# Reordering of the first DMA loads, a separate semaphore for the vector constants, and a later place for the decay-parameter set-up on the Scalar engine

A Trainium2 kernel in raw Bass, reviewed for correctness before it was run.

## The reference

~~~python
import jax, jax.numpy as jnp
from jax import lax
import numpy as np
D_MODEL = 1024
BATCH = 1
SEQ = 256
DEPTH = 1
DEC_BATCH = 1
DEC_SEQ = 2048
PAST_LEN = 128
MIX_POOL = D_MODEL // 4
MIX_LRU = D_MODEL // 2
MIX_CONV = D_MODEL // 4
MIX_WIDTH = MIX_POOL + MIX_LRU + MIX_CONV
IN_COLS = MIX_POOL + 2 * MIX_LRU + 2 * MIX_CONV
POOL_WINDOWS = (2, 4, 8, 16)
POOL_GROUPS = len(POOL_WINDOWS)
POOL_GROUP_WIDTH = MIX_POOL // POOL_GROUPS
LRU_HEADS = 8
LRU_HEAD_DIM = MIX_LRU // LRU_HEADS
LRU_CONV_WIDTH = 4
RG_C = 8.0
CONV_WIDTH = 31
CONV_GROUPS = 4
N_EXPERTS = 16
CAPACITY_FACTOR = 2
D_FF_EXPERT = 11 * D_MODEL // 8
RMS_EPS = 1e-6
GN_EPS = 1e-5
kernel_name = 'hybrid_pool_rglru_conformer_ec_encoder'
def rmsnorm(x, g):
    x32 = x.astype(jnp.float32)
    y = x32 * lax.rsqrt(jnp.mean(x32 * x32, axis=-1, keepdims=True) + RMS_EPS)
    return (y * g.astype(jnp.float32)).astype(x.dtype)
def group_norm(x, g, b, groups):
    B, S, C = x.shape
    x32 = x.astype(jnp.float32).reshape(B, S, groups, C // groups)
    mu = jnp.mean(x32, axis=-1, keepdims=True)
    var = jnp.mean(jnp.square(x32 - mu), axis=-1, keepdims=True)
    y = ((x32 - mu) * lax.rsqrt(var + GN_EPS)).reshape(B, S, C)
    return (y * g.astype(jnp.float32) + b.astype(jnp.float32)).astype(x.dtype)
def depthwise_conv(x, w, b, pad_lo, pad_hi):
    k, c = w.shape
    y = lax.conv_general_dilated(x, w.reshape(k, 1, c).astype(x.dtype), window_strides=(1,),
                                 padding=[(pad_lo, pad_hi)], dimension_numbers=('NWC', 'WIO', 'NWC'),
                                 feature_group_count=c)
    return y + b.astype(x.dtype)
def pool_mixer(u, w, scale):
    B, S, C = u.shape
    u32 = u.astype(jnp.float32)
    cs = jnp.concatenate([jnp.zeros((B, 1, C), jnp.float32), jnp.cumsum(u32, axis=1)], axis=1)
    pos = jnp.arange(S)
    outs = []
    for g, win in enumerate(POOL_WINDOWS):
        lo_c, hi_c = g * POOL_GROUP_WIDTH, (g + 1) * POOL_GROUP_WIDTH
        lo = jnp.clip(pos - win // 2, 0, S)
        hi = jnp.clip(pos + win // 2, 0, S)
        csg = cs[:, :, lo_c:hi_c]
        mean = (csg[:, hi] - csg[:, lo]) / (hi - lo).astype(jnp.float32)[None, :, None]
        outs.append(mean - u32[:, :, lo_c:hi_c])
    d = jnp.stack(outs, axis=2).astype(u.dtype)
    y = jnp.einsum('bsgi,gij->bsgj', d, w).reshape(B, S, C)
    return y * scale
def _linear_combine(left, right):
    a1, b1 = left
    a2, b2 = right
    return a1 * a2, a2 * b1 + b2
def rg_lru(u, wa, ba, wx, bx, lam, reverse):
    B, S, C = u.shape
    uh = u.reshape(B, S, LRU_HEADS, LRU_HEAD_DIM)
    r = jax.nn.sigmoid(jnp.einsum('bshi,hij->bshj', uh, wa).reshape(B, S, C) + ba)
    i = jax.nn.sigmoid(jnp.einsum('bshi,hij->bshj', uh, wx).reshape(B, S, C) + bx)
    log_a = -RG_C * r.astype(jnp.float32) * jax.nn.softplus(-lam.astype(jnp.float32))
    a = jnp.exp(log_a)
    b = jnp.sqrt(-jnp.expm1(2.0 * log_a)) * (i * u).astype(jnp.float32)
    _, h = lax.associative_scan(_linear_combine, (a, b), reverse=reverse, axis=1)
    return h.astype(u.dtype)
def conformer_conv(u, dw_w, dw_b, gn_g, gn_b, pw_w, pw_b):
    a, g = jnp.split(u, 2, axis=-1)
    v = a * jax.nn.sigmoid(g)
    v = depthwise_conv(v, dw_w, dw_b, CONV_WIDTH // 2, CONV_WIDTH // 2)
    v = jax.nn.silu(group_norm(v, gn_g, gn_b, CONV_GROUPS))
    return v @ pw_w + pw_b
def expert_choice_ffn(x, router_w, wg, wu, wd):
    B, S, D = x.shape
    n = B * S
    xt = x.reshape(n, D)
    aff = jax.nn.softmax((xt @ router_w).astype(jnp.float32), axis=-1)
    cap = max(1, CAPACITY_FACTOR * n // N_EXPERTS)
    gate, idx = lax.top_k(aff.T, cap)
    xe = xt[idx]
    h = jax.nn.silu(jnp.einsum('ecd,edf->ecf', xe, wg)) * jnp.einsum('ecd,edf->ecf', xe, wu)
    ye = jnp.einsum('ecf,efd->ecd', h, wd) * gate[..., None].astype(x.dtype)
    out = jnp.zeros((n, D), x.dtype).at[idx.reshape(-1)].add(ye.reshape(-1, D))
    return out.reshape(B, S, D)
def encoder_trunk(x, norm1_g, w_in, pool_w, pool_scale, lru_conv_w, lru_conv_b, lru_wa, lru_ba,
                  lru_wx, lru_bx, lru_lambda, conv_dw_w, conv_dw_b, conv_gn_g, conv_gn_b, conv_pw_w,
                  conv_pw_b, w_out, norm2_g, router_w, exp_w_gate, exp_w_up, exp_w_down, final_g):
    o1 = MIX_POOL
    o2 = o1 + MIX_LRU
    o3 = o2 + MIX_LRU
    for l in range(DEPTH):
        h = rmsnorm(x, norm1_g[l])
        z = h @ w_in[l]
        u_pool, u_lru, u_gate, u_conv = z[..., :o1], z[..., o1:o2], z[..., o2:o3], z[..., o3:]
        y_pool = pool_mixer(u_pool, pool_w[l], pool_scale[l])
        c = depthwise_conv(u_lru, lru_conv_w[l], lru_conv_b[l], LRU_CONV_WIDTH // 2, LRU_CONV_WIDTH // 2 - 1)
        y_fwd = rg_lru(c, lru_wa[l, 0], lru_ba[l, 0], lru_wx[l, 0], lru_bx[l, 0], lru_lambda[l, 0], False)
        y_bwd = rg_lru(c, lru_wa[l, 1], lru_ba[l, 1], lru_wx[l, 1], lru_bx[l, 1], lru_lambda[l, 1], True)
        y_lru = (y_fwd + y_bwd) * jax.nn.gelu(u_gate)
        y_conv = conformer_conv(u_conv, conv_dw_w[l], conv_dw_b[l], conv_gn_g[l], conv_gn_b[l],
                                conv_pw_w[l], conv_pw_b[l])
        x = x + jnp.concatenate([y_pool, y_lru, y_conv], axis=-1) @ w_out[l]
        x = x + expert_choice_ffn(rmsnorm(x, norm2_g[l]), router_w[l], exp_w_gate[l], exp_w_up[l], exp_w_down[l])
    return rmsnorm(x, final_g)
def setup_inputs(seed: int = 0) -> dict:
    key = jax.random.key(seed)
    ks = jax.random.split(key, 32)
    def nrm(k, shape, scale):
        return jax.random.normal(k, shape, jnp.float32) * scale
    a0 = jax.random.uniform(ks[13], (DEPTH, 2, MIX_LRU), jnp.float32, minval=0.9, maxval=0.999)
    lru_lambda = -jnp.log(jnp.expm1(-jnp.log(a0) / RG_C))
    return {
        'x_prompt': nrm(ks[0], (BATCH, SEQ, D_MODEL), 1.0),
        'x_sample': nrm(ks[1], (DEC_BATCH, DEC_SEQ, D_MODEL), 1.0),
        'norm1_g': 1.0 + nrm(ks[2], (DEPTH, D_MODEL), 0.05),
        'w_in': nrm(ks[3], (DEPTH, D_MODEL, IN_COLS), D_MODEL ** -0.5),
        'pool_w': nrm(ks[4], (DEPTH, POOL_GROUPS, POOL_GROUP_WIDTH, POOL_GROUP_WIDTH), POOL_GROUP_WIDTH ** -0.5),
        'pool_scale': 1.0 + nrm(ks[5], (DEPTH, MIX_POOL), 0.1),
        'lru_conv_w': nrm(ks[6], (DEPTH, LRU_CONV_WIDTH, MIX_LRU), LRU_CONV_WIDTH ** -0.5),
        'lru_conv_b': nrm(ks[7], (DEPTH, MIX_LRU), 0.02),
        'lru_wa': nrm(ks[8], (DEPTH, 2, LRU_HEADS, LRU_HEAD_DIM, LRU_HEAD_DIM), LRU_HEAD_DIM ** -0.5),
        'lru_ba': nrm(ks[9], (DEPTH, 2, MIX_LRU), 0.1),
        'lru_wx': nrm(ks[10], (DEPTH, 2, LRU_HEADS, LRU_HEAD_DIM, LRU_HEAD_DIM), LRU_HEAD_DIM ** -0.5),
        'lru_bx': nrm(ks[11], (DEPTH, 2, MIX_LRU), 0.1),
        'lru_lambda': lru_lambda,
        'conv_dw_w': nrm(ks[14], (DEPTH, CONV_WIDTH, MIX_CONV), CONV_WIDTH ** -0.5),
        'conv_dw_b': nrm(ks[15], (DEPTH, MIX_CONV), 0.02),
        'conv_gn_g': 1.0 + nrm(ks[16], (DEPTH, MIX_CONV), 0.05),
        'conv_gn_b': nrm(ks[17], (DEPTH, MIX_CONV), 0.02),
        'conv_pw_w': nrm(ks[18], (DEPTH, MIX_CONV, MIX_CONV), MIX_CONV ** -0.5),
        'conv_pw_b': nrm(ks[19], (DEPTH, MIX_CONV), 0.02),
        'w_out': nrm(ks[20], (DEPTH, MIX_WIDTH, D_MODEL), MIX_WIDTH ** -0.5),
        'norm2_g': 1.0 + nrm(ks[21], (DEPTH, D_MODEL), 0.05),
        'router_w': nrm(ks[22], (DEPTH, D_MODEL, N_EXPERTS), D_MODEL ** -0.5),
        'exp_w_gate': nrm(ks[23], (DEPTH, N_EXPERTS, D_MODEL, D_FF_EXPERT), D_MODEL ** -0.5),
        'exp_w_up': nrm(ks[24], (DEPTH, N_EXPERTS, D_MODEL, D_FF_EXPERT), D_MODEL ** -0.5),
        'exp_w_down': nrm(ks[25], (DEPTH, N_EXPERTS, D_FF_EXPERT, D_MODEL), D_FF_EXPERT ** -0.5),
        'final_g': 1.0 + nrm(ks[26], (D_MODEL,), 0.05),
    }
def reference(x_prompt, x_sample, norm1_g, w_in, pool_w, pool_scale, lru_conv_w, lru_conv_b, lru_wa,
              lru_ba, lru_wx, lru_bx, lru_lambda, conv_dw_w, conv_dw_b, conv_gn_g, conv_gn_b, conv_pw_w,
              conv_pw_b, w_out, norm2_g, router_w, exp_w_gate, exp_w_up, exp_w_down, final_g):
    weights = (norm1_g, w_in, pool_w, pool_scale, lru_conv_w, lru_conv_b, lru_wa, lru_ba, lru_wx, lru_bx,
               lru_lambda, conv_dw_w, conv_dw_b, conv_gn_g, conv_gn_b, conv_pw_w, conv_pw_b, w_out,
               norm2_g, router_w, exp_w_gate, exp_w_up, exp_w_down, final_g)
    y_prompt = encoder_trunk(x_prompt, *weights)
    y_sample = encoder_trunk(x_sample, *weights)
    return (y_prompt, y_sample)
_drawn_inputs = setup_inputs
def setup_inputs(seed=0):
    import zlib
    import numpy as np
    out = dict(_drawn_inputs(seed))
    spreads = {}
    factors = {'lru_ba': 4.298,
     'lru_bx': 3.808,
     'conv_dw_b': 4.917,
     'conv_gn_g': 2.748,
     'conv_gn_b': 7.018,
     'conv_pw_b': 6.141,
     'norm2_g': 2.762}
    for name, (base, spread) in spreads.items():
        noise = np.random.default_rng([zlib.crc32(name.encode()), seed]).standard_normal(out[name].shape)
        drawn = base * np.exp(spread * noise) if base else spread * noise
        out[name] = __import__('jax').numpy.asarray(drawn.astype(out[name].dtype))
    for name, factor in factors.items():
        out[name] = (out[name] * factor).astype(out[name].dtype)
    return out
~~~

## The kernel before

This version passed the check below.

Parts that the change does not touch are left out, as marked.

~~~python
from contextlib import ExitStack
import concourse.bass as bass
from concourse import mybir
F32 = mybir.dt.float32
F32R = mybir.dt.float32r
BF16 = mybir.dt.bfloat16
I32 = mybir.dt.int32
ALU = mybir.AluOpType
ACT = mybir.ActivationFunctionType
AX = mybir.AxisListType
P = 128
D = 1024
KD = D // P
SAMPLE, PROMPT = 2048, 256
T = SAMPLE + PROMPT
NT = T // P
ST = SAMPLE // P
PTL = PROMPT // P
E = 16
FF = 11 * D // 8
KF = FF // P
CAP_S = 2 * SAMPLE // E
CAP_P = 2 * PROMPT // E
SLOTS = CAP_S + CAP_P
NLRU = 4
RMS_EPS = 1e-6
GN_EPS = 1e-5
PAD = 16
ROW = PAD + SAMPLE + PAD + PROMPT + PAD
LO, HI = PAD, ROW - PAD
SEQ = [(PAD, SAMPLE), (PAD + SAMPLE + PAD, PROMPT)]
SEG = [(512 * s, PAD + 512 * s, 512) for s in range(SAMPLE // 512)] + [(SAMPLE, SEQ[1][0], PROMPT)]
NS = len(SEG)
C_IDENT, C_MEAN, C_TRI, C_ONES, C_SAME, C_IOTA = 0, 128, 256, 384, 512, 640
C_ID = 896
C_EDGE = C_ID + 2 * NT
C_INVW = C_EDGE + 32
C_CAP = C_INVW + 2
C_PART = C_CAP + 2 * E
C_N = C_PART + 2
V_DW = 0
V_DWB = V_DW + 62
V_GNG = V_DWB + 2
V_GNB = V_GNG + 2
V_PWB = V_GNB + 2
V_PSC = V_PWB + 2
V_LRU = V_PSC + 2
L_CW, L_CB, L_BA, L_BX, L_LAM, L_N = 0, 4, 5, 7, 9, 11
V_N = V_LRU + NLRU * L_N
RAW, SPLIT = 6, 5
AHEAD = SPLIT - 1
CHUNKS = 2 * KF + KD
PER_SLOT = CHUNKS // RAW
PARTS = P // CAP_P
LATE = 4 * (3 * NT * E + 2 * 2 * E + 3 * NT + 6 * P) + 2 * (6 * NT * E + 3 * P) + 768
GELU_K = 1.5957691216057308
# ... lines 57 to 79 left out
def encoder_layer(nc, x, consts, vecs, norm1_g, w_in, pool_w, lru_wa, lru_wx, conv_pw_w, w_out,
                  norm2_g, router_w, w_gate, w_up, w_down, final_g, y):
    ctx = ExitStack()
    with ctx:
        sem_of = lambda name: ctx.enter_context(nc.semaphore(name))
# ... lines 85 to 97 left out
        keep = Region(base)
        cst = keep.take("cst", [P, C_N], F32)
        vec = keep.take("vec", [P, V_N], F32)
        tri_bf = keep.take("tri_bf", [P, P], BF16)
        ones_bf = keep.take("ones_bf", [P, P], BF16)
        iota_bf = keep.take("iota_bf", [P, CAP_S], BF16)
        gain_a_at = keep.at
        gain_a = keep.take("gain_a", [P, D], F32)
        router = keep.take("router", [P, KD, E], F32)
        ssq = keep.take("ssq", [P, 3, 4], F32)
        sdev = keep.take("sdev", [P, 3, 4], F32)
        rstd = keep.take("rstd", [P, 3, 4], F32)
        sp = keep.take("sp", [P, 8, NLRU, 2], F32)
        vec_l = keep.take("vec_l", [P, L_N], F32)
        sp_l = keep.take("sp_l", [P, 2, 2], F32)
        moving = keep.take("moving", [P, NT, 5], BF16)
# ... lines 114 to 173 left out
        assert s3.at <= raw_at, (s3.at, raw_at)
        raw = Region(raw_at).take("raw", [P, RAW, KF * P], F32)
        s5 = Region(keep.at)
        w_h = s5.take("w_h", [P, SPLIT, KF * P], F32R)
        w_l = s5.take("w_l", [P, SPLIT, KF * P], F32R)
        x_h = s5.take("x_h", [P, KD, SLOTS], F32R)
        x_l = s5.take("x_l", [P, KD, SLOTS], F32R)
        h_h = s5.take("h_h", [P, KF, SLOTS], F32R)
        h_l = s5.take("h_l", [P, KF, SLOTS], F32R)
        gathered = s5.take("gathered", [P, 3, D], F32)
        y_rows_sb = s5.take("y_rows_sb", [P, 2, D], F32)
        y_rows_p = s5.take("y_rows_p", [P, 2, P], F32)
        y_part = s5.take("y_part", [P, KD, CAP_P], F32)
        yT = s5.take("yT", [P, 2, CAP_S], F32)
        sig = s5.take("sig", [P, 2, SLOTS], F32)
        hid = s5.take("hid", [P, 2, SLOTS], F32)
        onehot = s5.take("onehot", [P, NT, CAP_S], BF16)
        assert s5.at <= raw_at, (s5.at, raw_at)
        s6 = Region(keep.at)
        fin_x = s6.take("fin_x", [P, 4, D], F32)
        fin_y = s6.take("fin_y", [P, 2, D], F32)
        fin_sq = s6.take("fin_sq", [P, D], F32)
        ps = ctx.enter_context(nc.psum_tensor("ps", [P, 8, 512], F32))
        mixed = nc.dram_tensor("mixed", [D, T], F32, kind="Internal").ap()
        resid = nc.dram_tensor("resid", [T, D], F32, kind="Internal").ap()
        resid_parts = resid.rearrange("t (c n) -> (t c) n", n=P)
        tokens = nc.dram_tensor("tokens", [T, D], F32, kind="Internal").ap()
        ident = cst[:, C_IDENT:C_IDENT + P]
        mean_w = cst[:, C_MEAN:C_MEAN + P]
        cst_ld = sem_of("cst_ld")
        passed = sem_of("passed")
        gain_a_ld, gain_b_ld = sem_of("gain_a_ld"), sem_of("gain_b_ld")
        bd_zeroed = sem_of("bd_zeroed")
        bdp_ld = sem_of("bdp_ld")
        bdw_ld = sem_of("bdw_ld")
        act_step, dve_step, pool_step = sem_of("act_step"), sem_of("dve_step"), sem_of("pool_step")
        n1_xld = [sem_of(f"n1_xld{q}") for q in range(4)]
        n1_sd, n1_hr, n1_tr = sem_of("n1_sd"), sem_of("n1_hr"), sem_of("n1_tr")
        n1_eva, n1_evd = sem_of("n1_eva"), sem_of("n1_evd")
        sp_ready, sp_set, bf_set = sem_of("sp_ready"), sem_of("sp_set"), sem_of("bf_set")
        rows_zeroed = sem_of("rows_zeroed")
        w_ld = [sem_of(f"w_ld{p}") for p in range(2)]
        seg_full, seg_out = sem_of("seg_full"), sem_of("seg_out")
        glu = sem_of("glu")
        conv_done = sem_of("conv_done")
        mean_full, centred, gn_norm, gn_sil, gn_out = (sem_of(n) for n in
            ("mean_full", "centred", "gn_norm", "gn_sil", "gn_out"))
        squared, gn_aff = sem_of("squared"), sem_of("gn_aff")
        pooled = sem_of("pooled")
        mix_st = [sem_of(f"mix_st{i}") for i in range(5)]
        u_conv = sem_of("u_conv")
        bd_hi, bd_lo, u_hi, u_lo = (sem_of(n) for n in ("bd_hi", "bd_lo", "u_hi", "u_lo"))
        gate_t, lru_nb, lru_s, lru_i = (sem_of(n) for n in ("gate_t", "lru_nb", "lru_s", "lru_i"))
        ge_arg, ge_sig, ge_out = (sem_of(n) for n in ("ge_arg", "ge_sig", "ge_out"))
        lru_out = sem_of("lru_out")
        wo_ld = [sem_of(f"wo_ld{q}") for q in range(4)]
        wo_hi, wo_lo = sem_of("wo_hi"), sem_of("wo_lo")
        mi_ld = [sem_of(f"mi_ld{p}") for p in range(2)]
        s3x_ld = [sem_of(f"s3x_ld{p}") for p in range(2)]
# ... lines 233 to 253 left out
        PER_L = 6
        FIRST_W = [10, 12, 11, 13, 0, 1, 2, 6]
        FIRST_G = [G_A0, G_G0, G_A1, G_G1, G_P0, G_P1, G_U, G_GT]
# ... lines 257 to 265 left out
        HH0 = 2
        YTR0 = 2
        YOUT0 = 2
        def over_tiles(e, body, step=None, per=0):
            for t in range(2):
                body(t, t, 0)
            with e.Fori(0, NT // 2 - 2) as i:
                if step:
                    step.enter(i, per)
                for p in range(2):
                    body(2 * i + 2 + p, p, i + 1)
                if step:
                    step.leave(NT // 2 - 2)
            for t in range(NT - 2, NT):
                body(t, t % 2, t // 2)
        def ring_tiles(e, body, step=None, per=0):
            for t in range(2):
                body(t, t, 0)
            with e.Fori(0, (NT - 2) // 4) as i:
                if step:
                    step.enter(i, per)
                for q in range(4):
                    body(4 * i + q + 2, (q + 2) % 4, i + (q + 2) // 4)
                if step:
                    step.leave((NT - 2) // 4)
        block = ctx.enter_context(nc.Block())
        @block.sync
        def _(sp_eng):
            e = sp_eng
            e.dma_start(cst[:], consts).then_inc(cst_ld, 16)
            e.dma_start(vec[:], vecs).then_inc(cst_ld, 16)
            e.dma_start(gain_a[:], norm1_g.partition_broadcast(P)).then_inc(gain_a_ld, 16)
            w_tile = lambda c: w_in.rearrange("(k p) n -> p k n", p=P)[:, :, bass.ds(c * P, P)]
            def w_load(n, c):
                if n >= 2:
                    e.wait_ge(seg_full, NS * (FIRST_G[n - 2] + 1))
                e.dma_start(w_ring[:, n % 2, :, :], w_tile(c)).then_inc(w_ld[n % 2], 16)
            def n1_load(t, q):
                wait(e, n1_hr, t - 3)
                apart(e, passed)
                e.dma_start(n1_x[:, q, :], x_rows(t)).then_inc(n1_xld[q], 16)
            for t in range(4):
                n1_load(t, t)
            for n in range(2):
                w_load(n, FIRST_W[n])
            for t in (4, 5):
                n1_load(t, t % 4)
            with e.Fori(0, (NT - 6) // 4) as i:
                for q in range(4):
                    n1_load(4 * i + 6 + q, (q + 2) % 4)
            def bd_load(l):
                for d in range(2):
                    for h in range(2):
                        for g, src in ((0, lru_wa), (1, lru_wx)):
                            e.dma_start(bd_w[64 * h:64 * h + 64, 2 * d + g, 64 * h:64 * h + 64],
                                        src[d, bass.ds(2 * l + h, 1), :, :].rearrange("a i j -> i (a j)")
                                        ).then_inc(bdw_ld, 16)
            e.wait_ge(bd_zeroed, 2)
            for g in range(4):
                h = g % 2
                e.dma_start(bd_pool[64 * h:64 * h + 64, g // 2, 64 * h:64 * h + 64],
                            pool_w[g, :, :]).then_inc(bdp_ld, 16)
            e.dma_start(pw_sb[:], conv_pw_w.rearrange("(k p) n -> p k n", p=P)).then_inc(bdp_ld, 16)
            bd_load(0)
            for n in range(2, 8):
                w_load(n, FIRST_W[n])
            def store_row(src, tile, s):
                for (c0, n), t0 in zip(SEQ, (0, SAMPLE)):
                    e.dma_start(mixed[bass.ds(tile * P, P), t0:t0 + n], rows[:, src, c0:c0 + n]
                                ).then_inc(mix_st[s], 16)
            e.wait_ge(seg_out, NS * (G_PM0 + 1))
            store_row(10, 0, 0)
            e.wait_ge(seg_out, NS * (G_PM1 + 1))
# ... lines 339 to 342 left out
            store_row(4, 7, 3)
            with e.Fori(0, NLRU - 1) as l:
                for n, c in ((0, 3 + l), (1, 7 + l)):
                    e.wait_ge(seg_full, NS * (G_LOOP + PER_L * l - 1 + n))
# ... lines 347 to 354 left out
            for k in range(KD):
                if k < 2:
                    e.wait_ge(seg_full, NS * (G_LOOP + PER_L * (NLRU - 2) + 5 + k))
                elif k < 4:
                    e.wait_ge(u_conv, NLRU)
                else:
                    e.wait_ge(wo_lo, k - 3)
                e.dma_start(wo_in(k), w_out[k * P:(k + 1) * P, :]).then_inc(wo_ld[k % 4], 16)
            e.wait_ge(lru_out, NLRU)
            store_row(6, 2 + NLRU - 1, 4)
            for s in range(4):
                e.wait_ge(mix_st[s], 32)
            e.wait_ge(mix_st[4], 32 * NLRU)
            mix_v = mixed.rearrange("(k p) t -> p k t", p=P)
            def s3_load(t, p):
# ... lines 370 to 394 left out
            s3_load(0, 0)
            e.dma_start(gain_b[:], norm2_g.partition_broadcast(P)).then_inc(gain_b_ld, 16)
            e.dma_start(router[:], router_w.rearrange("(k p) n -> p k n", p=P)).then_inc(gain_b_ld, 16)
            s3_load(1, 1)
# ... lines 399 to 405 left out
            for t in (NT - 2, NT - 1):
                resid_store(t, t % 2)
                tokens_store(t, t % 2)
            e.dma_start(gain_a[:], final_g.partition_broadcast(P)).then_inc(gain_a_ld, 16)
            with e.Fori(0, E - 1) as ex:
                for n in range(CHUNKS):
# ... lines 412 to 445 left out
        def _(pool):
# ... lines 447 to 456 left out
            Z, A, B = (10, 11), 6, 9
            for i in range(2):
# ... lines 459 to 472 left out
                for c0, n in SEQ:
                    for first, c in ((0, c0), (8, c0 + n - 8)):
                        edge = cst[:, C_EDGE + 16 * i + first:C_EDGE + 16 * i + first + 8]
                        step.done(e.tensor_tensor(a[:, c:c + 8], a[:, c:c + 8], edge, ALU.mult))
                step.wait()
                step.link(e.tensor_scalar(a[:, LO:HI], a[:, LO:HI], cst[:, C_INVW + i:C_INVW + i + 1],
                                          None, ALU.mult))
                e.tensor_tensor(z[:, LO:HI], a[:, LO:HI], z[:, LO:HI], ALU.subtract).then_inc(pooled, 1)
# ... lines 481 to 484 left out
            mid = slice(LO, HI)
            with e.Fori(0, NLRU) as l:
                e.wait_ge(ge_arg, l + 1)
                e.tensor_tensor(rows[:, 6, mid], rows[:, 6, mid], rows[:, 8, mid], ALU.mult).then_inc(ge_out, 1)
# ... lines 489 to 503 left out
                                         ).then_inc(x_got, 16)
                e.wait_ge(x_got, 48 * nx + 48)
            def pool_expert(ex, last):
                e.tensor_copy(part_cur[:], part_next[:])
                e.tensor_copy(idx_cur[:], idx_next[:]).then_inc(list_moved, 1)
                e.tensor_copy(gate_cur[:], gate_next[:]).then_inc(list_moved, 1)
                e.wait_ge(list_moved, 2 * ex + 2)
                if not last:
                    gather(ex + 1)
                e.wait_ge(y_out, YOUT0 + 2 * ex + 2)
                apart(e, passed)
                for b in range(2):
                    e.indirect_dma_start(resid, bass.IndirectOffsetOnAxis(ap=idx_cur[:, b:b + 1], axis=0),
                                         y_rows_sb[:, b, :], None, compute_op=ALU.add).then_inc(added, 16)
                for half in range(2):
                    e.indirect_dma_start(resid_parts, bass.IndirectOffsetOnAxis(ap=part_cur[:, half:half + 1], axis=0),
                                         y_rows_p[:, half, :], None, compute_op=ALU.add).then_inc(added, 16)
                e.wait_ge(added, 64 * ex + 64)
            for p in range(2):
                e.wait_ge(tok_st[p], 16 * NT // 2)
                e.wait_ge(resid_st[p], 16 * NT // 2)
            gather(0)
            with e.Fori(0, E - 1) as ex:
                pool_expert(ex, False)
            pool_expert(E - 1, True)
        @block.scalar
        def _(act):
            e = act
            step = Steps(e, act_step)
            e.wait_ge(cst_ld, 32)
            lam = vec[:, V_LRU:V_LRU + NLRU * L_N].rearrange("p (l n) -> p l n", n=L_N)[:, :, L_LAM:L_LAM + 2]
            step.link(e.activation(sp[:, 0, :, :], lam, ACT.Abs))
            e.activation(sp[:, 1, :, :], sp[:, 0, :, :], ACT.Exp, scale=-1.0).then_inc(sp_ready, 1)
            def rms(x_ap, junk, which, q, ready):
                one = slice(q, q + 1)
                step.link(e.activation(junk, x_ap, ACT.Square, accum_out=ssq[:, which, one]))
                e.activation(sdev[:, which, one], ssq[:, which, one], ACT.Sqrt, bias=RMS_EPS,
                             scale=1.0 / D).then_inc(ready, 1)
            def n1_evac(t, p):
                e.wait_ge(n1_tr, t + 1)
                apart(e, passed)
                e.activation(normT[:, 0:4, bass.ds(t * P, P)],
                             ps[:, 4 + 2 * p, :].rearrange("p (k n) -> p k n", n=P), ACT.Identity
                             ).then_inc(n1_eva, 1)
            def n1_tile(t, q, k):
                p = q % 2
                e.wait_ge(n1_xld[q], 16 * k + 16)
                rms(n1_x[:, q, :], n1_sq[:], 0, q, n1_sd)
                if not (isinstance(t, int) and t == 0):
                    n1_evac(t - 1, 1 - p)
            ring_tiles(e, n1_tile, step, 4)
            n1_evac(NT - 1, 1)
            def evac(g, row, func, between=(), **kw):
                for s, (t0, c0, n) in enumerate(SEG):
                    e.wait_ge(seg_full, NS * g + s + 1)
                    e.activation(rows[:, row, c0:c0 + n], ps[:, s, 0:n], func, **kw).then_inc(seg_out, 1)
                    for at, work in between:
                        if at == s:
                            work()
            V, C, S = (0, 3), (2, 4), (1, 5)
            def gn_square(i):
                for s, (t0, c0, n) in enumerate(SEG):
                    e.wait_ge(centred, NS * i + s + 1)
                    e.activation(rows[:, V[i], c0:c0 + n], rows[:, C[i], c0:c0 + n],
                                 ACT.Square).then_inc(squared, 1)
            def gn_scale(i):
                evac((G_VAR0, G_VAR1)[i], V[i], ACT.Ln, bias=GN_EPS)
                e.wait_ge(seg_out, NS * ((G_VAR0, G_VAR1)[i] + 1))
                e.activation(rows[:, V[i], LO:HI], rows[:, V[i], LO:HI], ACT.Exp, scale=-0.5
                             ).then_inc(gn_norm, 1)
            def gn_affine(i):
                g, b = vec[:, V_GNG + i:V_GNG + i + 1], vec[:, V_GNB + i:V_GNB + i + 1]
                e.wait_ge(gn_sil, i + 1)
                step.link(e.activation(rows[:, S[i], LO:HI], rows[:, C[i], LO:HI], ACT.Sigmoid,
                                       scale=g, bias=b))
                e.activation(rows[:, C[i], LO:HI], rows[:, C[i], LO:HI], ACT.Identity, scale=g, bias=b
                             ).then_inc(gn_aff, 1)
            def bd_high(l):
                e.wait_ge(bdw_ld, 16 * 8 * (l + 1))
                if not (isinstance(l, int) and l == 0):
                    e.wait_ge(seg_full, NS * (G_LOOP + PER_L * (l - 1) + 4))
                e.activation(bd_parts[:, 0, :, :], bd_w[:], ACT.Copy).then_inc(bd_hi, 1)
# ... lines 586 to 601 left out
            gn_scale(1)
            evac(G_PM0, 10, ACT.Identity, scale=vec[:, V_PSC:V_PSC + 1])
            gn_affine(1)
            evac(G_PM1, 11, ACT.Identity, scale=vec[:, V_PSC + 1:V_PSC + 2])
            bd_high(0)
            for s in (0, 1):
                e.wait_ge(mix_st[s], 32)
            for i in range(2):
                e.wait_ge(gn_out, i + 1)
                evac(G_PW0 + i, C[i], ACT.Identity, bias=vec[:, V_PWB + i:V_PWB + i + 1],
                     between=((1, lambda: u_high(0)),) if i == 1 else ())
            for s in (2, 3):
# ... lines 614 to 620 left out
            def lru_tile(l, last):
                at = lambda n: vec_l[:, n:n + 1]
                spc = lambda k, d: sp_l[:, k - 5, d:d + 1]
                step.done(e.activation(vec_l[:], vec[:, bass.ds(V_LRU + l * L_N, L_N)], ACT.Identity))
                step.link(e.activation(sp_l[:].unsqueeze(2), sp[:, 5:7, bass.ds(l, 1), :], ACT.Identity))
                g0 = G_LOOP + PER_L * l
                def gate(d, k):
# ... lines 628 to 643 left out
                for d in range(2):
                    r, ex = rows[:, 3 * d, LO:HI], rows[:, 3 * d + 2, LO:HI]
                    step.link(e.activation(ex, r, ACT.Exp, scale=spc(6, d)))
                    e.activation(r, r, ACT.Tanh, scale=spc(5, d)).then_inc(gate_t, 1)
                for d in range(2):
                    e.wait_ge(lru_nb, 2 * l + d + 1)
                    r = rows[:, 3 * d, LO:HI]
                    e.activation(r, r, ACT.Sqrt, scale=-1.0).then_inc(lru_s, 1)
                if last:
                    wo_high(4, 5, 6, 7)
                if not last:
# ... lines 655 to 658 left out
                    evac(G_LOOP + PER_L * l + 5, 8, ACT.Identity, between=((1, lambda: u_high(l + 1)),))
            with e.Fori(0, NLRU - 1) as l:
                step.enter(l, 4)
                lru_tile(l, False)
                step.leave(NLRU - 1)
            lru_tile(NLRU - 1, True)
            def mix_hi(t, p, k):
                e.wait_ge(mi_ld[p], 16 * k + 16)
# ... lines 667 to 683 left out
            e.wait_ge(sm_max, 1)
            e.activation(aff[:], aff[:], ACT.Exp).then_inc(sm_exp, 1)
            def high(ex, m):
                e.wait_ge(raw_ld[m % RAW], 16 * (PER_SLOT * ex + m // RAW + 1))
# ... lines 688 to 694 left out
            def scaled_rows(ex, half):
                e.wait_ge(y_tr, YTR0 + KD * ex + 4 * half + 4)
                for b in range(2):
                    e.activation(y_rows_sb[:, b, 512 * half:512 * half + 512], ps[:, 5 + b, :],
                                 ACT.Copy, scale=gate_cur[:, b:b + 1])
                e.activation(y_rows_p[:, half, :], ps[:, 7, 0:P], ACT.Copy, scale=gate_cur[:, 2:3]
                             ).then_inc(y_out, 1)
            def act_expert(ex, last):
# ... lines 703 to 709 left out
                        e.activation(sig[:, j % 2, :], ps[:, 2 * (j % 2), 0:SLOTS], ACT.Sigmoid
                                     ).then_inc(sig_done, 1)
                    if 2 <= n <= 2 * KF and n % 2 == 0:
                        j = n // 2 - 1
                        e.wait_ge(rel, REL0 + PER_REL * ex + j + 1)
                        e.activation(h_h[:, j, :], hid[:, j % 2, :], ACT.Copy).then_inc(hh_done, 1)
                    if n >= 2 * KF and not last:
                        x_high(ex + 1, n - 2 * KF)
                    if n == 2 * KF + 4:
                        e.wait_ge(list_moved, 2 * ex + 2)
                        scaled_rows(ex, 0)
                scaled_rows(ex, 1)
            e.wait_ge(out_full, 2 * NT)
            for m in range(AHEAD):
                high(0, m)
            for k in range(KD):
                x_high(0, k)
            with e.Fori(0, E - 1) as ex:
                act_expert(ex, False)
            act_expert(E - 1, True)
            def f_tile(t, q, k):
                e.wait_ge(fx_ld[q], 16 * k + 16)
                rms(fin_x[:, q, :], fin_sq[:], 2, q, f_sd)
            ring_tiles(e, f_tile, step, 4)
        @block.tensor
        def _(pe):
            e = pe
            e.sem_inc(w_used, W_USED0)
            e.sem_inc(y_tr, YTR0)
            e.wait_ge(cst_ld, 32)
            def turn(bank, src, cols=(0, 4)):
                for k in range(*cols):
                    c = (k - cols[0]) * P
                    ins = e.transpose(ps[:, bank, c:c + P], src(k), ident)
                return ins
            def n1_tile(t, p, k):
                e.wait_ge(n1_hr, t + 1)
                wait(e, n1_eva, t - 1)
                wait(e, n1_evd, t - 1)
                src = lambda k: n1_h[:, p, k * P:(k + 1) * P]
                turn(4 + 2 * p, src, (0, 4))
                turn(5 + 2 * p, src, (4, 8)).then_inc(n1_tr, 1)
            for t in range(2):
                n1_tile(t, t, 0)
            with e.Fori(0, NS - 1) as s:
                for q in range(4):
                    n1_tile(4 * s + q + 2, q % 2, 0)
                    if q == 2:
                        wait(e, n1_eva, 4 * s + 4)
                        wait(e, n1_evd, 4 * s + 4)
                        e.wait_ge(w_ld[0], 16)
                        for k in range(KD):
                            ins = e.matmul(ps[:, bass.ds(s, 1), :].rearrange("p a n -> p (a n)"),
                                           w_ring[:, 0, k, :], normT[:, k, bass.ds(512 * s, 512)],
                                           start=k == 0, stop=k == KD - 1)
                        ins.then_inc(seg_full, 1)
            e.wait_ge(n1_eva, NT)
            e.wait_ge(n1_evd, NT)
            def segments(g, mats):
# ... lines 769 to 822 left out
            def lru_tile(l, last):
# ... lines 824 to 831 left out
                if not last:
                    for n in range(2):
                        e.wait_ge(w_ld[n], 16 * (4 + l + 1))
                        z_tile(G_LOOP + PER_L * l + 4 + n, (l, n))
            with e.Fori(0, NLRU - 1) as l:
                lru_tile(l, False)
            lru_tile(NLRU - 1, True)
            def out_half(t, p, h):
                cols = slice(512 * h, 512 * h + 512)
# ... lines 841 to 896 left out
            for g in range(2):
                ins = e.transpose(ps[:, 6, g * E:(g + 1) * E], thr_row[:, g, :], cst[0:E, C_IDENT:C_IDENT + E])
            ins.then_inc(thr_wide, 1)
            def ranks(mask):
# ... lines 901 to 926 left out
            def x_turn(nx, k):
# ... lines 928 to 934 left out
                for b in range(3):
                    n = P if b < 2 else CAP_P
                    ins = e.transpose(ps[:, x_bank(nx, k), b * P:b * P + n], gathered[0:n, b, k * P:(k + 1) * P],
                                      cst[0:n, C_IDENT:C_IDENT + n])
                ins.then_inc(x_tr, 1)
            def y_turn(ex, dd):
# ... lines 941 to 979 left out
                        for k in range(KF):
                            if dd == 0 and k == KF - 1:
                                e.wait_ge(hl_done, KF * ex + KF)
                            for lhs, rhs in ((wl, h_h), (wh, h_l), (wh, h_h)):
                                m += 1
                                ins = e.matmul(ps[:, bank, 0:SLOTS], lhs(k), rhs[:, k, :],
                                               start=m == 1, stop=m == 3 * KF)
                    ins.then_inc(w_used, 1)
                    if n == 12 and not last:
                        slot_list(ex + 1)
                    if n > 2 * KF:
                        y_turn(ex, n - 2 * KF - 1)
                    if n >= 2 * KF and not last:
                        x_turn(ex + 1, n - 2 * KF)
                y_turn(ex, KD - 1)
            slot_list(0)
            for k in range(KD):
                x_turn(0, k)
            with e.Fori(0, E - 1) as ex:
                pe_expert(ex, False)
            pe_expert(E - 1, True)
        @block.vector
        def _(dve):
            e = dve
            step = Steps(e, dve_step)
            e.sem_inc(rel, REL0)
            e.sem_inc(hh_done, HH0)
            e.sem_inc(y_out, YOUT0)
            e.wait_ge(gain_a_ld, 16)
            e.wait_ge(cst_ld, 32)
            def normed(out, x_ap, gain, which, q, before):
                one = slice(q, q + 1)
                step.link(e.reciprocal(rstd[:, which, one], sdev[:, which, one]))
                before()
                return e.scalar_tensor_tensor(out=out, in0=x_ap, scalar=rstd[:, which, one], in1=gain[:],
                                              op0=ALU.mult, op1=ALU.mult)
            def n1_evac(t, p):
                e.wait_ge(n1_tr, t + 1)
                e.tensor_copy(normT[:, 4:8, bass.ds(t * P, P)],
                              ps[:, 5 + 2 * p, :].rearrange("p (k n) -> p k n", n=P)).then_inc(n1_evd, 1)
            def n1_tile(t, q, k):
                p = q % 2
                e.wait_ge(n1_sd, t + 1)
                normed(n1_h[:, p, :], n1_x[:, q, :], gain_a, 0, q,
                       lambda: wait(e, n1_tr, t - 1)).then_inc(n1_hr, 1)
                if not (isinstance(t, int) and t == 0):
                    n1_evac(t - 1, 1 - p)
            ring_tiles(e, n1_tile, step, 4)
            n1_evac(NT - 1, 1)
            e.tensor_copy(tri_bf[:], cst[:, C_TRI:C_TRI + P]).then_inc(bf_set, 1)
            e.tensor_copy(ones_bf[:], cst[:, C_ONES:C_ONES + P]).then_inc(bf_set, 1)
            e.tensor_copy(iota_bf[:], cst[:, C_IOTA:C_IOTA + CAP_S]).then_inc(bf_set, 1)
            e.tensor_copy(moving[:, :, 0:2], cst[:, C_ID:C_ID + 2 * NT].rearrange("p (t c) -> p t c", c=2)
                          ).then_inc(bf_set, 1)
            e.memset(list_sb[:], 0.0).then_inc(bf_set, 1)
            S = lambda k: sp[:, k, :, :]
            lam = vec[:, V_LRU:V_LRU + NLRU * L_N].rearrange("p (l n) -> p l n", n=L_N)[:, :, L_LAM:L_LAM + 2]
            e.wait_ge(sp_ready, 1)
            step.link(e.tensor_scalar(S(2), S(1), 2.0, None, ALU.add))
            step.link(e.reciprocal(S(3), S(2)))
            step.link(e.tensor_tensor(S(2), S(1), S(3), ALU.mult))
            step.link(e.tensor_tensor(S(3), S(2), S(2), ALU.mult))
            step.link(e.tensor_scalar(S(4), S(3), 1.0 / 17, None, ALU.mult))
            for n in range(15, 1, -2):
                step.link(e.scalar_tensor_tensor(out=S(4), in0=S(4), scalar=1.0 / n, in1=S(3),
                                                 op0=ALU.add, op1=ALU.mult))
            step.link(e.scalar_tensor_tensor(out=S(4), in0=S(4), scalar=1.0, in1=S(2),
                                             op0=ALU.add, op1=ALU.mult))
            step.link(e.tensor_scalar(S(7), lam, -1.0, 0.0, ALU.mult, ALU.max))
            step.link(e.scalar_tensor_tensor(out=S(7), in0=S(4), scalar=2.0, in1=S(7),
                                             op0=ALU.mult, op1=ALU.add))
            e.tensor_scalar(S(5), S(7), 4.0, None, ALU.mult).then_inc(sp_set, 1)
            e.tensor_scalar(S(6), S(7), -8.0, None, ALU.mult).then_inc(sp_set, 1)
            mid = slice(LO, HI)
            V, C, G = (0, 3), (2, 4), (1, 5)
            def centre(i, *segs):
                for s in segs:
                    t0, c0, n = SEG[s]
                    q = NS * i + s
# ... lines 1059 to 1061 left out
            for i in range(2):
# ... lines 1063 to 1065 left out
                e.wait_ge(glu, i + 1)
                tap = lambda k: vec[:, V_DW + 31 * i + k:V_DW + 31 * i + k + 1]
                step.link(e.tensor_scalar(rows[:, c, mid], rows[:, v, LO - 15:HI - 15], tap(0),
                                          vec[:, V_DWB + i:V_DWB + i + 1], ALU.mult, ALU.add))
                for k in range(1, 31):
                    ins = e.scalar_tensor_tensor(out=rows[:, c, mid], in0=rows[:, v, LO - 15 + k:HI - 15 + k],
# ... lines 1072 to 1082 left out
            def lru_conv(l):
                at = lambda n: vec[:, bass.ds(V_LRU + l * L_N + n, 1)]
                u, c = rows[:, 7, :], rows[:, 9, mid]
                step.link(e.tensor_scalar(c, u[:, LO - 2:HI - 2], at(L_CW), at(L_CB), ALU.mult, ALU.add))
# ... lines 1087 to 1121 left out
            def lru_tile(l, last):
# ... lines 1123 to 1151 left out
                if not last:
# ... lines 1153 to 1156 left out
                    e.wait_ge(mix_st[4], 32 * (l + 1))
            with e.Fori(0, NLRU - 1) as l:
                step.enter(l, 15)
                lru_tile(l, False)
                step.leave(NLRU - 1)
            lru_tile(NLRU - 1, True)
            def mix_low(t, p):
                e.wait_ge(mi_hi, t + 1)
# ... lines 1165 to 1217 left out
            step.done(e.memset(two_bits[:], 3 << 28))
            step.done(e.tensor_copy(same_e[:], cst[:, C_SAME:C_SAME + P]))
            step.link(e.memset(aff_t[:, 2, :], -1.0))
            e.wait_ge(aff_turned, 1)
            step.done(e.tensor_copy(aff_t[:, 0:2, :], ps[:, 7, 0:2 * P].rearrange("p (h n) -> p h n", n=P)))
            step.link(e.tensor_copy(aff_t[0:PTL * E, 2, :], ps[0:PTL * E, 7, 2 * P:3 * P]))
            caps = cst[:, C_CAP:C_CAP + 2 * E:E]
            with e.Fori(0, 5) as i:
                step.enter(i, 42)
# ... lines 1227 to 1250 left out
            def compare(out, op, ready, lim):
                for tiles, cols, n in groups:
                    lims = lim[:, cols].unsqueeze(1).to_broadcast([P, n, E])
                    e.tensor_tensor(out[:, tiles, :], aff[:, tiles, :], lims, op).then_inc(ready, 1)
            cap = cst[:, C_CAP:C_CAP + 2 * E]
            lim = thr[:]
            compare(over, ALU.is_gt, rk_in, lim)
# ... lines 1258 to 1291 left out
            def read_list(nx):
# ... lines 1293 to 1301 left out
                step.done(e.scalar_tensor_tensor(out=part_next[:], in0=list_tok[:].to_broadcast([P, 2]),
                                                 scalar=float(KD), in1=cst[:, C_PART:C_PART + 2],
                                                 op0=ALU.mult, op1=ALU.add))
                e.tensor_tensor(gate_next[:], list_tmp[:], list_sb[:, :, 4], ALU.add).then_inc(list_ready, 1)
# ... lines 1306 to 1351 left out
            dve_expert(E - 1, True)
            e.wait_ge(gain_a_ld, 32)
            def f_tile(t, q, k):
                p, before = q % 2, 2 * k + q // 2
                e.wait_ge(f_sd, t + 1)
                normed(fin_y[:, p, :], fin_x[:, q, :], gain_a, 2, q,
                       lambda: wait(e, f_st[p], 16 * before)).then_inc(f_y, 1)
            ring_tiles(e, f_tile, step, 4)
# ... lines 1360 to 1385 left out
def kernel(**inputs):
# ... lines 1387 to 1391 left out
    v = [a["conv_dw_w"][0].reshape(31, 2, P).transpose(2, 1, 0).reshape(P, 62),
         cols(a["conv_dw_b"][0]), cols(a["conv_gn_g"][0]), cols(a["conv_gn_b"][0]),
         cols(a["conv_pw_b"][0]), cols(a["pool_scale"][0])]
    for l in range(NLRU):
        q = slice(l * P, (l + 1) * P)
        v += [a["lru_conv_w"][0][:, q].T, a["lru_conv_b"][0][q][:, None], a["lru_ba"][0][:, q].T,
              a["lru_bx"][0][:, q].T, a["lru_lambda"][0][:, q].T]
    arrays = {
        "x": np.concatenate([a["x_sample"][0], a["x_prompt"][0]], axis=0),
        "consts": shape_constants(np),
        "vecs": np.concatenate(v, axis=1),
        "norm1_g": a["norm1_g"][0], "w_in": a["w_in"][0], "pool_w": a["pool_w"][0],
        "lru_wa": a["lru_wa"][0], "lru_wx": a["lru_wx"][0], "conv_pw_w": a["conv_pw_w"][0],
        "w_out": a["w_out"][0], "norm2_g": a["norm2_g"][0], "router_w": a["router_w"][0],
# ... lines 1406 to 1410 left out
    args = [nc.dram_tensor(k, w.shape, mybir.dt.from_np(w.dtype), kind="ExternalInput").ap()
            for k, w in arrays.items()]
    args.append(nc.dram_tensor("y", (T, D), F32, kind="ExternalOutput").ap())
# ... lines 1414 to 1418 left out
~~~

## The change

The change shortens the kernel's start so that the first norm begins as soon as the first token tile and its gain have landed. The Sync queue now issues token tile 0, then `gain_a`, then the shape constants, then tiles 1 to 3, then the per-channel vectors, which get their own semaphore `vec_ld`. The Scalar and Vector engines no longer wait for the constants before the norm loop; they wait after it, where they first use them. The `Abs` and `Exp` that start the softplus of lambda move behind the norm loop on the Scalar engine.

~~~diff
--- before.py
+++ after.py
@@ -199,9 +199,9 @@
         resid_parts = resid.rearrange("t (c n) -> (t c) n", n=P)
         tokens = nc.dram_tensor("tokens", [T, D], F32, kind="Internal").ap()
         ident = cst[:, C_IDENT:C_IDENT + P]
         mean_w = cst[:, C_MEAN:C_MEAN + P]
-        cst_ld = sem_of("cst_ld")
+        cst_ld, vec_ld = sem_of("cst_ld"), sem_of("vec_ld")
         passed = sem_of("passed")
         gain_a_ld, gain_b_ld = sem_of("gain_a_ld"), sem_of("gain_b_ld")
         bd_zeroed = sem_of("bd_zeroed")
         bdp_ld = sem_of("bdp_ld")
@@ -291,11 +291,8 @@
         block = ctx.enter_context(nc.Block())
         @block.sync
         def _(sp_eng):
             e = sp_eng
-            e.dma_start(cst[:], consts).then_inc(cst_ld, 16)
-            e.dma_start(vec[:], vecs).then_inc(cst_ld, 16)
-            e.dma_start(gain_a[:], norm1_g.partition_broadcast(P)).then_inc(gain_a_ld, 16)
             w_tile = lambda c: w_in.rearrange("(k p) n -> p k n", p=P)[:, :, bass.ds(c * P, P)]
             def w_load(n, c):
                 if n >= 2:
                     e.wait_ge(seg_full, NS * (FIRST_G[n - 2] + 1))
@@ -303,10 +300,14 @@
             def n1_load(t, q):
                 wait(e, n1_hr, t - 3)
                 apart(e, passed)
                 e.dma_start(n1_x[:, q, :], x_rows(t)).then_inc(n1_xld[q], 16)
-            for t in range(4):
+            n1_load(0, 0)
+            e.dma_start(gain_a[:], norm1_g.partition_broadcast(P)).then_inc(gain_a_ld, 16)
+            e.dma_start(cst[:], consts).then_inc(cst_ld, 16)
+            for t in range(1, 4):
                 n1_load(t, t)
+            e.dma_start(vec[:], vecs).then_inc(vec_ld, 16)
             for n in range(2):
                 w_load(n, FIRST_W[n])
             for t in (4, 5):
                 n1_load(t, t % 4)
@@ -529,12 +530,8 @@
         @block.scalar
         def _(act):
             e = act
             step = Steps(e, act_step)
-            e.wait_ge(cst_ld, 32)
-            lam = vec[:, V_LRU:V_LRU + NLRU * L_N].rearrange("p (l n) -> p l n", n=L_N)[:, :, L_LAM:L_LAM + 2]
-            step.link(e.activation(sp[:, 0, :, :], lam, ACT.Abs))
-            e.activation(sp[:, 1, :, :], sp[:, 0, :, :], ACT.Exp, scale=-1.0).then_inc(sp_ready, 1)
             def rms(x_ap, junk, which, q, ready):
                 one = slice(q, q + 1)
                 step.link(e.activation(junk, x_ap, ACT.Square, accum_out=ssq[:, which, one]))
                 e.activation(sdev[:, which, one], ssq[:, which, one], ACT.Sqrt, bias=RMS_EPS,
@@ -552,8 +549,13 @@
                 if not (isinstance(t, int) and t == 0):
                     n1_evac(t - 1, 1 - p)
             ring_tiles(e, n1_tile, step, 4)
             n1_evac(NT - 1, 1)
+            e.wait_ge(cst_ld, 16)
+            e.wait_ge(vec_ld, 16)
+            lam = vec[:, V_LRU:V_LRU + NLRU * L_N].rearrange("p (l n) -> p l n", n=L_N)[:, :, L_LAM:L_LAM + 2]
+            step.link(e.activation(sp[:, 0, :, :], lam, ACT.Abs))
+            e.activation(sp[:, 1, :, :], sp[:, 0, :, :], ACT.Exp, scale=-1.0).then_inc(sp_ready, 1)
             def evac(g, row, func, between=(), **kw):
                 for s, (t0, c0, n) in enumerate(SEG):
                     e.wait_ge(seg_full, NS * g + s + 1)
                     e.activation(rows[:, row, c0:c0 + n], ps[:, s, 0:n], func, **kw).then_inc(seg_out, 1)
@@ -735,9 +737,9 @@
         def _(pe):
             e = pe
             e.sem_inc(w_used, W_USED0)
             e.sem_inc(y_tr, YTR0)
-            e.wait_ge(cst_ld, 32)
+            e.wait_ge(cst_ld, 16)
             def turn(bank, src, cols=(0, 4)):
                 for k in range(*cols):
                     c = (k - cols[0]) * P
                     ins = e.transpose(ps[:, bank, c:c + P], src(k), ident)
@@ -1005,9 +1007,8 @@
             e.sem_inc(rel, REL0)
             e.sem_inc(hh_done, HH0)
             e.sem_inc(y_out, YOUT0)
             e.wait_ge(gain_a_ld, 16)
-            e.wait_ge(cst_ld, 32)
             def normed(out, x_ap, gain, which, q, before):
                 one = slice(q, q + 1)
                 step.link(e.reciprocal(rstd[:, which, one], sdev[:, which, one]))
                 before()
@@ -1025,8 +1026,10 @@
                 if not (isinstance(t, int) and t == 0):
                     n1_evac(t - 1, 1 - p)
             ring_tiles(e, n1_tile, step, 4)
             n1_evac(NT - 1, 1)
+            e.wait_ge(cst_ld, 16)
+            e.wait_ge(vec_ld, 16)
             e.tensor_copy(tri_bf[:], cst[:, C_TRI:C_TRI + P]).then_inc(bf_set, 1)
             e.tensor_copy(ones_bf[:], cst[:, C_ONES:C_ONES + P]).then_inc(bf_set, 1)
             e.tensor_copy(iota_bf[:], cst[:, C_IOTA:C_IOTA + CAP_S]).then_inc(bf_set, 1)
             e.tensor_copy(moving[:, :, 0:2], cst[:, C_ID:C_ID + 2 * NT].rearrange("p (t c) -> p t c", c=2)
~~~

## The check

The check is the build for the chip, then a run in the instruction-level simulator with its race detector on. The run must end, and the outputs must be finite and agree with the reference within bounds. The ways it can end:

A. it passes
B. a data race: two accesses to the same memory (SBUF, PSUM or DRAM) that nothing orders, a PSUM bank conflict among them
C. a semaphore race: a wait that different increments can meet, or an increment or clear that is not ordered with a wait and can change what the wait sees
D. deadlock or hang: instructions wait on each other for ever, whether the build finds the cycle, the simulator stops, or the run times out
E. NaN or inf turns up in an output or on the way
F. wrong values: finite, but they differ from the reference by more than the check allows
G. a read of memory that was never written or still holds another tile's data, or an access out of bounds
H. the build refuses the kernel: no space, an operand or instruction that the hardware rules do not allow, or a check of the builder such as low-precision accumulation
I. the chip stops the program with an error

## The review, before the run

**Semaphore counts.** `cst_ld` had two DMAs, 32 in all; now only `cst` increments it, so its final value is 16. Any wait left at 32 would hang. The visible waits are Scalar, Tensor and Vector, and each now reads `e.wait_ge(cst_ld, 16)`. `vec_ld` gets one DMA of 16, with waits of 16 on Scalar and Vector. `gain_a_ld` still goes to 16 and, after the final reload, to 32; both waits match. The Pool prologue is not shown in full, so a leftover wait of 32 there is a count that cannot be read. The diff replaces every visible one.

**Readers of `cst`.**
- Tensor waits for 16 before its first `transpose` with `ident`.
- Vector's norm loop uses only `sdev`, `rstd`, `n1_x`, `gain_a` and PSUM. Its first `cst` read, the `tri_bf` copy, follows the new waits.
- Pool reads the edge and `C_INVW` columns for the sums that it forms in row 6 from pool rows 10 and 11. Those rows come from projected segments. Tensor passes `cst_ld` before any `seg_full`, and Scalar passes it before any `evac` increments `seg_out`, so the order reaches Pool transitively.

**Readers of `vec`.** Scalar reads `lam`, the group-norm, bias and pool-scale columns, and `vec_l`, all after `e.wait_ge(vec_ld, 16)`. Vector reads taps and `lam` after the same wait. Tensor takes no `vec` operand in the code shown.

**`gain_a`.** It is loaded right after tile 0. Vector keeps `e.wait_ge(gain_a_ld, 16)` before `normed`. The `final_g` overwrite stays far down the Sync program, behind the stores that depend on Vector's work.

**Sync order and deadlock.** `n1_load(0..3)` ask for `n1_hr` at -3 to 0, so they need no progress. The loads of `gain_a`, `cst` and `vec` are all issued before `n1_load(4, 0)`, the first load that needs `n1_hr` to reach 1. Tile 0 needs `n1_xld[0]`, `n1_sd` and `gain_a_ld`; the transposes need `cst_ld`. All are issued by then. The two `w_load` calls with n below 2 do not wait.

**`sp_ready` cycle.** Scalar now increments it after its last `n1_evac`. Vector waits for it only after its own norm loop and last `n1_evac`. Scalar's loop needs `n1_tr`, hence Vector's `n1_hr`, from inside that loop, so no cycle forms. `sp_set` is produced afterwards, and its consumer is the recurrent part.

**Step counters.** `act_step` now starts the loop at 0 instead of 1. Two peeled tiles give 2, then four trips of four links, as `step.enter(i, 4)` states, give 18. The `Abs` link makes 19. Vector already starts the same `ring_tiles` with a fresh `Steps` and links after it, so this use of the helper is proven.

**Scalar hazards.** `Exp` reads `sp[:, 0]` after `step.link` on `Abs`. `sp` lies in the persistent region, so moving its first write creates no overlap with the norm buffers. `rms` takes a float bias and scale, with nothing from `cst`. `lam` is defined before its only use in that block.

**PSUM.** Banks 4 to 7 hold the transposes and banks 0 to 3 the first segments, with the same waits on `n1_eva` and `n1_evd`. Tensor still waits for NT on both before any further segment. The change removes no edge between Tensor and an evacuating engine. The Trainium skill's PSUM page warns that two engines on one bank collide, but the waits that keep them apart stand unchanged.

**Build.** One more semaphore is added; the visible names are far from the 256 that the skill's overview gives. Shapes, buffers and dtypes are the same, and so is the arithmetic.

**Least trusted place.** Pool's start and its unguarded reads of `cst`: a forgotten wait would hang, and a Pool read before any projected segment would race. The visible data flow argues against both.

Chances: A 91%, B 3%, C 1%, D 3%, E 0.5%, F 0.5%, G 0.5%, H 0.4%, I 0.1%.

Forecast: A.

## The result

The version passed the check.

## Which parts matter

Each of these was run through the same check:

- the change without its part at lines 295 to 297 (from `e.dma_start(cst[:], consts).then_inc(cst_ld, 16)`) of the kernel before: failed with a data race ("RaceCondition: Single-core race (core 0) / WRITE(gain_a_54) without proper synchronization with prior op WRITE(gain_a_54) that updates gain_a_ld to 16, but this WRITE only waited on gain_a_ld >= 0. Both are SDMA packets (numbered per (queue, engine) ring, over the whole run, in the order their producers registered them): prior is packets on HWDGE queue of SP (qSPDynamicHW) engines 0,1,2,3,4,5,6,7,8,9,10,11,12,13,14,15 (#2 on engine 0); current is packets on HWDGE queue of SP (qSPDynamicHW) engines 0,1,2,3,4,5,6,7,8,9,10,11,12,13,14,15 (#4 on engine 0): s")
- the change without its part at lines 307 to 536 (from `for t in range(4):`) of the kernel before: deadlocked ("DeadlockException: Deadlock detected! / simulate(): machine quiescent with 19 timeline(s) still parked — deadlock: /   core 0 I-1039: parked on SemWait { wait: SyncWait { sync_type: semaphore, id: 100, ant_name: Some("cst_ld"), wait_mode: sem_ge_imm, wait_value: Some(32), wait_reg: None }, receive_overhead_ns: 8 }")

## Why

**Counts on `cst_ld`.** After the change only `e.dma_start(cst[:], consts).then_inc(cst_ld, 16)` raises it in the code shown, so it ends at 16. The Scalar, Tensor and Vector waits all read `e.wait_ge(cst_ld, 16)`. Any wait left at 32 would hang.

The run without lines 307 to 536 hangs at a wait for 32, but for a wider reason. Sync has lost the old loads and has not gained the new ones, so nothing shown raises `cst_ld`. Scalar keeps its old `e.wait_ge(cst_ld, 32)`, which stands before its norm loop. The message reports an instruction parked on `cst_ld` with value 32. It names no engine, but Tensor and Vector wait for 16 there, so Scalar's line is the visible match. No engine holds this semaphore back; the increment is missing, so a wait for 16 could not be met there either. The full version's pass also settles the Pool prologue, which the review could not count: a wait for 32 there would have hung.

**One load per buffer.** `gain_a` must be written once before its users. Without the part at lines 295 to 297, the old and the new load are both issued from Sync, with no wait on `gain_a_ld` shown between them. The detector reports `WRITE(gain_a_54)` against an earlier write on the same queue, where the current write "only waited on gain_a_ld >= 0". Sharing a queue did not order them. In the full version one early write remains. Vector passes `e.wait_ge(gain_a_ld, 16)` before `normed`, and the `final_g` reload comes much later, after the token stores.

**A semaphore for `vec`.** Of the two, Tensor reads only `cst` in the code shown. Had `vec` stayed on `cst_ld` while Tensor waited for 16, increments of either load could have met that wait (not run). `vec_ld` removes the doubt: Scalar and Vector each wait for 16 on both semaphores before their first use of `vec`.

**Loads ahead of the blocking wait.** `n1_load` waits on `n1_hr` for t - 3, which asks for nothing real up to t = 3. Sync issues `gain_a`, `cst` and `vec` before `n1_load(4, 0)`, the first that needs a normed tile. A `gain_a` load placed after that point would close a cycle: Vector needs it before the first `n1_hr` (not run). The same holds for `cst` only once Vector waits for `n1_tr`, since Tensor's transposes need `ident`.

**The moved `sp_ready`.** Scalar raises it after its last `n1_evac`. Vector's wait for it also follows Vector's last `n1_evac`. Nothing in either norm loop depends on it. Were Vector's wait before its loop, Scalar's last `n1_evac` would wait for `n1_tr`, Tensor for `n1_hr`, and Vector for `sp_ready` (not run).

**Step counter.** The moved `step.link` leaves two links in the peeled tiles and 4 × 4 in the loop, matching `step.enter(i, 4)`. Vector already entered `ring_tiles` with a fresh counter.

**Not settled.** Pool's waits before its edge reads are among the lines left out, so its path from the `cst` load to its edge reads is inferred from data flow and supported by the pass. The inside of `Steps` is likewise not shown. Both partial runs mix several edits; neither tests the new load order or the later `sp` set-up alone. No run shows a time.

## On a chip

The simulator pass does not show that the start is faster on a chip, where DMA completion times differ. The new waits fit the stated rule: the Trainium skill's page "DMA: Bandwidth & Descriptors" says the full 16 means all data has landed, and each new wait is for 16 on a semaphore that has received only one load by then. No chip run is shown.

## The review in hindsight

The forecast was right. Two steps decided it. The first is the count, "only `cst` increments it, so its final value is 16". The second is the issue order, "The loads of `gain_a`, `cst` and `vec` are all issued before `n1_load(4, 0)`, the first load that needs `n1_hr` to reach 1". The `sp_ready` argument was also traced through the right chain of `n1_tr` and `n1_hr`.

The review named Pool as the least trusted place and said why a leftover wait would hang. The pass closes that count. Its sentence "so the order reaches Pool transitively" rests on Pool waits that it had not read; it marked the doubt at the end and kept 3% each for a race and a hang.

One gap is real but harmless here. The review counts `vec_ld` and lists the reads behind its waits. It does not say why a separate semaphore is needed once Tensor waits for 16: two loads on one semaphore would let increments of either meet that wait.

## What to carry to other kernels

When a load is taken off a shared semaphore, recount the final value and revisit every wait on the old one; a wait left at 32 here could not be met. The partial run that deadlocked at such a wait also lacked the load itself, so it does not test the leftover count alone. When a load is moved, make sure the old copy is gone, since two loads of one buffer from the same queue were reported as a race. Give a load its own semaphore if some engine needs it alone while another load on that semaphore, issued with no wait between the two, may be in flight, because an intermediate value of the shared count then does not tell which data has landed.
